# A change to a kernel

A Trainium2 kernel in raw Bass. Each change is traced through the code before it is run; then its result is given, and at the end why.

## The inputs

From the reference program:

~~~python
D_MODEL = 1024
BATCH = 1
SEQ = 512
DEPTH = 2
WINDOWS = (128, 512, 2048)
DILATIONS = (1, 4, 16)
N_GROUPS = 3
HEADS_PER_GROUP = 8
HEAD_DIM = 128
N_ATTN_HEADS = N_GROUPS * HEADS_PER_GROUP
ATTN_OUT_WIDTH = HEADS_PER_GROUP * HEAD_DIM
QKV_WIDTH = N_GROUPS * 3 * HEADS_PER_GROUP * HEAD_DIM
NUM_BUCKETS = 32
MAX_DISTANCE = 2048
LRU_WIDTH = D_MODEL
LRU_BLOCKS = 4
LRU_BLOCK_WIDTH = LRU_WIDTH // LRU_BLOCKS
LRU_CONV_WIDTH = 4
LRU_C = 8.0
D_FF = 3 * D_MODEL
FFN_CONV_WIDTH = 3
RMS_EPS = 1e-6
NEG_INF = -1e30
N_ATTN_LAYERS = (DEPTH + 1) // 2
N_LRU_LAYERS = DEPTH // 2
HEAD_DIM_2 = 64
Q_BLOCK = 128
ROPE_THETA = 10000.0
EPS = 1e-6
NSA_HEADS = 8
NSA_KV_GROUPS = 2
NSA_CMP_LEN = 32
NSA_CMP_STRIDE = 16
NSA_CMP_HIDDEN = 128
NSA_SEL_LEN = 64
NSA_SEL_TOPK = 16
NSA_WINDOW = 512
FORCE_SCORE = 1e9
NSA_WIDTH = NSA_HEADS * HEAD_DIM_2
NSA_KV_WIDTH = NSA_KV_GROUPS * HEAD_DIM_2
FOX_HEADS = 8
FOX_WIDTH = FOX_HEADS * HEAD_DIM_2
MEM_LEN = 256
MEM_HEADS = 4
N_BRANCH = 3
def setup_inputs(seed=0):
    out = dict(first_inputs(seed))
    for name, value in second_inputs(seed + 1).items():
        if name != "x":
            out[name + "_2"] = value
    return out
def setup_inputs(seed=0):
    import zlib
    import numpy as np
    out = dict(_drawn_inputs(seed))
    spreads = {}
    factors = {'lru_ga_b': 8.0,
     'lru_gx_b': 8.0,
     'mem_2': 2.729,
     'norm_g_2': 6.051,
     'mem_norm_g_2': 8.0,
     'nsa_q_norm_2': 8.0,
     'nsa_k_norm_2': 8.0,
     'cmp_pe_k_2': 8.0,
     'cmp_w1_k_2': 3.739,
     'cmp_w2_k_2': 3.663,
     'cmp_pe_v_2': 8.0,
     'fox_q_norm_2': 8.0,
     'fox_k_norm_2': 8.0,
     'mem_q_norm_2': 8.0,
     'mem_k_norm_2': 8.0}
    for name, (base, spread) in spreads.items():
        noise = np.random.default_rng([zlib.crc32(name.encode()), seed]).standard_normal(out[name].shape)
        drawn = base * np.exp(spread * noise) if base else spread * noise
        out[name] = __import__('jax').numpy.asarray(drawn.astype(out[name].dtype))
    for name, factor in factors.items():
        out[name] = (out[name] * factor).astype(out[name].dtype)
    return out
~~~

## The kernel

This version passes the check below. Parts that the changes do not touch are left out, as marked.

~~~python
from contextlib import ExitStack
import numpy as np
import concourse.bass as bass
from concourse import mybir
F32 = mybir.dt.float32
F32R = mybir.dt.float32r
BF16 = mybir.dt.bfloat16
I32 = mybir.dt.int32
ACT = mybir.ActivationFunctionType
ALU = mybir.AluOpType
AX_X = mybir.AxisListType.X
P = 128
T = 512
D = 1024
DC = D // P
TT = T // P
FC = 3 * D // P
NEG = -1.0e30
SLOTS = 3
EPS = 1e-6
# ... lines 21 to 24 left out
HD = 64
M = 256
MT = M // P
CMP_L, CMP_S = 32, 16
NC = T // CMP_S - 1
LAYER_COLS = 2 * DC + 9 + 2 * CMP_L + P + HD
C_NORM, C_MEMNORM, C_GAINS, C_PE, C_W2 = 0, DC, 2 * DC, 2 * DC + 9, 2 * DC + 9 + 2 * CMP_L
G_NSA_Q, G_CMP_K, G_SEL_K, G_WIN_K, G_FOX_Q, G_FOX_K, G_MEM_Q, G_MEM_K, G_FOX_BIAS = range(9)
# ... lines 33 to 38 stand in the diff
    def __init__(self, sem):
        self.sem, self.n, self.value, self.counted, self.engine = sem, 0, {}, False, None
    def on(self, instruction, key=None, by=1):
        instruction.then_inc(self.sem, by)
        if not self.counted:
            assert self.engine in (None, instruction.name), "events of one semaphore come from one engine"
            self.engine = instruction.name
        self.n += by
        self.value[key] = self.n
        return self.sem, self.n
    def __getitem__(self, key):
        return self.sem, self.value[key] if self.counted else 1
class Signals:
    def __init__(self, nc, ctx):
        self.every = []
        def new(name):
            self.every.append(Signal(ctx.enter_context(nc.semaphore(name))))
            return self.every[-1]
        self.unit_loaded = [new(f"unit_loaded_{s}") for s in range(SLOTS)]
        self.gains_loaded, self.ident_loaded = new("gains_loaded"), new("ident_loaded")
        self.x_loaded = [new(f"x_loaded_{k}") for k in range(DC // 2)]
        self.lru_loaded, self.taps_loaded = new("lru_cols_loaded"), new("taps_loaded")
        self.bias_loaded = [new(f"bias_loaded_{s}") for s in range(2)]
        self.consts_loaded = new("consts_loaded")
        self.w1_loaded, self.mem_loaded = new("cmp_w1_loaded"), new("mem_loaded")
        self.out_stored = new("out_stored")
        self.unit_hi, self.unit_split, self.post_added = new("unit_hi_done"), new("unit_split"), new("post_added")
        self.unit_multiplied = new("unit_multiplied")
        self.tokens_summed, self.factor_spread = new("tokens_summed"), new("factor_spread")
        self.logits_ready, self.turned = new("logits_ready"), new("turned")
        self.weighted, self.rows_turned = new("values_weighted"), new("rows_turned")
        self.rotated, self.compressed = new("rotated"), new("compressed")
        self.hi_done, self.squared = new("hi_done"), new("squared")
        self.wide_ready, self.bank_copied = new("factor_wide_ready"), new("bank_copied")
        self.exponentials, self.turned_out = new("exponentials_done"), new("turned_copied_out")
        self.rows_out, self.act_step = new("rows_copied_out"), new("function_applied")
        self.forget_biased = new("forget_biased")
        self.ones_set = new("ones_set")
        self.lo_done, self.factor_found = new("lo_done"), new("factor_found")
        self.evicted, self.residual_added = new("bank_evicted"), new("residual_added")
        self.squares_added, self.dve_step = new("squares_added"), new("vector_step_done")
        self.biased, self.maximum, self.normalized = new("logits_biased"), new("maximum_found"), new("rows_normalized")
        self.stored, self.roped = new("output_stored"), new("roped")
        self.prepared, self.gate_rows, self.short_turned_out = new("layer_prepared"), new("gate_rows_ready"), new("short_turned_copied_out")
        self.sums_read, self.gated = new("group_sums_read"), new("output_gated")
        self.widened = new("factor_widened")
class Counting:
    def __init__(self, name):
        self.name = name
    def op(self, *args, **kw):
# ... lines 89 to 96 left out
    def take(self, name, shape, dt=F32):
        size = 2 if dt == BF16 else 4
        for n in shape[1:]:
            size *= n
        step = 512 if size >= 512 else 32
        self.at = -(-self.at // step) * step
        t = self.nc.alloc_sbuf_tensor_at(name, shape, dt, offset=self.at)
        self.at += -(-size // 32) * 32
        return t
class Factor:
    def __init__(self, area, name, n_tiles=TT, heads=False):
        self.by_token = area.take(f"{name}_by_token", [P, TT])
        self.wide = area.take(f"{name}_wide", [P, n_tiles * P])
# ... lines 110 to 116 stand in the diff
        self.n_tiles, self.n, self.banks, self.heads = n_tiles, n_tiles * P, banks, heads
        self.wide = r.wide[:, 0:n_tiles * P]
    def head_factor(self, heads):
        r, w = self.r, self.n_tiles * heads
        return (r.by_token if heads == 1 else r.by_head)[:, 0:w], r.by_square[heads][:, 0:w]
class Core:
    def __init__(self, nc, ctx, t):
        self.nc, self.t, self.s = nc, t, Signals(nc, ctx)
        self.bank = [ctx.enter_context(nc.psum_tensor(f"bank{b}", [P, T], F32)) for b in range(8)]
        a = Area(nc, 1152)
        self.w_raw = [a.take(f"w_raw{s}", [P, D]) for s in range(SLOTS)]
# ... lines 128 to 134 stand in the diff
        self.block_one(a.at)
        self.block_two(a.at)
        self.u = 0
    def block_one(self, at):
# ... lines 139 to 143 left out
        self.r = Factor(a, "factor")
# ... lines 145 to 150 left out
        self.v = [[a.take(f"v{s}{g}", [P, TT, P]) for g in range(GROUPS)] for s in range(2)]
# ... lines 152 to 167 left out
    def block_two(self, at):
        right = Area(self.nc, 219648)
        self.kk = right.take("consts", [P, CONST_COLS])
        self.cols = right.take("both_layers_cols", [P, 2, LAYER_COLS])
# ... lines 172 to 179 left out
        self.xw = flat[:, CMP_L * P:CMP_L * (P + 2 * NC)].rearrange("p (l n) -> p l n", l=CMP_L)
# ... lines 181 to 184 left out
        self.sel_v, self.win_v = a.take("sel_v", [P, TT, P]), a.take("win_v", [P, TT, P])
        self.mem_k, self.mem_v = a.take("mem_k", [P, 4, M]), a.take("mem_v", [P, MT, T])
        self.cmp_k = [a.take(f"cmp_k{j}", [P, NC]) for j in range(2)]
        self.at_st = [a.take(f"at_st{j}", [P, 6]) for j in range(6)]
        self.cmp_v = a.take("cmp_v", [NC, P])
        self.gate = a.take("gate_rows", [P, TT, 32])
        self.fox_base, self.fox_rhs = a.take("fox_base", [P, T], BF16), a.take("fox_rhs", [P, T], BF16)
        self.nsa_scale, self.nsa_minus = a.take("nsa_scale", [P, 8 * TT]), a.take("nsa_minus", [P, 8 * TT])
        self.mem_scale, self.mem_minus = a.take("mem_scale", [P, 4 * TT]), a.take("mem_minus", [P, 4 * TT])
# ... lines 194 to 196 left out
        work = a.at
# ... lines 198 to 201 left out
        assert a.at == work
        self.ep_sq = [a.take(f"ep_sq{j}", [P, T]) for j in range(2)]
        self.ep_vt = [a.take(f"ep_vt{j}", [P, T]) for j in range(2)]
# ... lines 205 to 211 stand in the diff
        self.ep_wide = [Area(self.nc, a.at).take("ep_wide0", [P, T]), Area(self.nc, ropes).take("ep_wide1", [P, T])]
        self.mem_sq = [a.take(f"mem_square{j}", [P, M]) for j in range(2)]
        self.mem_r = Factor(a, "mem_factor", MT, heads=True)
# ... lines 215 to 221 stand in the diff
        self.ml, self.mh, self.mem = a.take("mem_lo", [P, DC, M], F32R), a.take("mem_hi", [P, DC, M], F32R), a.take("mem_in", [P, DC, M])
        a = Area(self.nc, 195072)
        self.z_sq = [a.take(f"z_square{j}", [P, T]) for j in range(DC)]
# ... lines 225 to 231 left out
        a = Area(self.nc, work)
        self.at_p = [a.take(f"at_p{j}", [P, T]) for j in range(3)]
        self.at_pt = [a.take(f"at_pt{j}", [P, T]) for j in range(3)]
        self.o_rows = [[a.take(f"o_rows{s}{j}", [P, TT, P]) for j in range(3)] for s in range(2)]
# ... lines 236 to 254 left out
    def memory_norm(self, layer):
        return Norm(("mem", layer), self.mem, self.cols[:, layer, C_MEMNORM:C_MEMNORM + DC], self.mh, self.ml, self.mem_sq, self.mem_r,
                    MT, banks=(4, 4), heads=True)
# ... lines 258 to 261 left out
    for layer in range(2):
# ... lines 263 to 267 left out
    for layer in range(2):
# ... lines 269 to 274 left out
def pe_unit(pe, c, key, jobs):
# ... lines 276 to 278 left out
    for out, tiles, start, stop in jobs:
        for n, (tile, rh, rl) in enumerate(tiles):
# ... lines 281 to 283 left out
            last = pe.matmul(out, lo[:, w], rh, start=False, stop=stop and n == len(tiles) - 1)
# ... lines 285 to 291 left out
def pe_together(pe, c, keys, outs, hi, lo, ready):
    first = c.u
    assert c.order[first:first + len(keys)] == keys
    for k in range(DC):
# ... lines 296 to 298 left out
        for u, out in enumerate(outs):
            if k == 0:
                pe.wait_ge(*c.s.unit_split[first + u])
# ... lines 302 to 304 left out
            last = pe.matmul(out, wl[:, w], hi[:, k, :], start=False, stop=k == DC - 1)
# ... lines 306 to 308 left out
def pe_sum_tokens(pe, c, bank, sq, n_tiles, first, last, key):
    for t in range(n_tiles):
        m = pe.matmul(bank[:, t:t + 1], sq[:, t * P:t * P + P], c.ones[:, 0:1], start=first and t == 0, stop=last, skip_group_check=True)
    c.s.tokens_summed.on(m, key)
def pe_spread(pe, c, bank, r, n_tiles, key):
    for t in range(n_tiles):
        m = pe.matmul(bank[:, t * P:t * P + P], r[:, t:t + 1].to_broadcast([P, P]), c.ident[:, :], is_transpose=True)
    c.s.factor_spread.on(m, key)
def pe_norm_sum(pe, c, z, k):
    pe.wait_ge(*c.s.squared[z.name, k])
    pe_sum_tokens(pe, c, c.bank[z.banks[0]], z.sq[k % len(z.sq)], z.n_tiles, k == 0, k == DC - 1, (z.name, k))
def pe_norm_spread(pe, c, z):
    pe.wait_ge(*c.s.factor_found[z.name])
    pe_spread(pe, c, c.bank[z.banks[1]], z.r.by_token, z.n_tiles, z.name)
# ... lines 323 to 331 left out
    pe.wait_ge(*c.s.wide_ready[z.name])
def pe_post_begin(pe, c, name):
    pe.wait_ge(*c.s.squares_added[name, DC - 1])
# ... lines 335 to 341 stand in the diff
        act.wait_ge(*c.s.tokens_summed[z.name, k - len(z.sq)])
    c.s.squared.on(act.activation(z.sq[k % len(z.sq)][:, 0:z.n], z.src[:, k, :], ACT.Square), (z.name, k))
def act_norm_wide(act, c, z):
    act.wait_ge(*c.s.factor_spread[z.name])
    c.s.wide_ready.on(act.activation(z.wide, c.bank[z.banks[1]][:, 0:z.n], ACT.Copy), z.name)
def dve_norm_chunk(dve, c, z, k):
# ... lines 348 to 383 stand in the diff
    dve.wait_ge(*c.s.factor_found[z.name])
    c.s.dve_step.on(dve.tensor_tensor(r.by_square[1][:, 0:n], r.by_token[:, 0:n], r.by_token[:, 0:n], ALU.mult))
    d = c.s.dve_step.on(dve.tensor_copy(r.by_head[:, 0:2 * n].rearrange("p (t h) -> p t h", h=2), r.by_token[:, 0:n].unsqueeze(2).to_broadcast([P, n, 2])))
    dve.wait_ge(*d)
# ... lines 388 to 395 stand in the diff
    c.s.dve_step.on(dve.scalar_tensor_tensor(c.sq[k % 2][:, :], c.y[:, k, :], gain[:, k:k + 1], c.bank[6][:, :], ALU.mult, ALU.mult), (name, k))
def dve_post_chunk(dve, c, name, gain, k):
# ... lines 398 to 401 left out
def pool_post(pool, c, name):
    for k in range(DC):
        pool.wait_ge(*c.s.dve_step[name, k])
        c.s.post_added.on(pool.tensor_tensor(c.x[:, k, :], c.x[:, k, :], c.sq[k % 2][:, :], ALU.add), (name, k))
# ... lines 406 to 410 left out
def dve_norm_start(dve, c, z, post=None, gain=None):
    if post:
        dve_post_begin(dve, c, post, gain)
    for k in range(DC + 1):
        if post and k < DC:
            dve_post_chunk(dve, c, post, gain, k)
# ... lines 417 to 424 stand in the diff
        if n >= len(banks):
            pe.wait_ge(*c.s.bank_copied[name, n - len(banks)])
        for q in range(pieces):
            if ready and n == begun and ready(q):
                pe.wait_ge(*ready(q))
            pe_project(pe, c, keys[n * pieces + q], c.bank[banks[n % len(banks)]][:, :], hi, lo, q * DC, q == 0, q == pieces - 1)
def act_out(act, c, name, keys, banks, pieces=1):
    for n in range(DC):
        b = c.bank[banks[n % len(banks)]]
# ... lines 434 to 438 left out
def dve_out(dve, c, name):
    d = c.s.dve_step.on(dve.memset(c.acc[:, :], 0.0))
    for n in range(DC):
        dve.wait_ge(*d)
        dve.wait_ge(*c.s.squared[name, n])
        d = c.s.squares_added.on(dve.tensor_tensor(c.acc[:, :], c.acc[:, :], c.sq[n % 2][:, :], ALU.add), (name, n))
def residues(ap):
    return ap.rearrange("p (u r) -> p r u", r=DIL)
def in_order(ap, kind, g):
    return ap.rearrange("p (a b) -> p a b", a=TT) if g == 0 and kind != "q" else residues(ap)
# ... lines 449 to 468 left out
def pe_values_one(pe, c, a, r):
# ... lines 470 to 474 left out
    rows = [c.v[s][0][:, j, :] for j in range(TT)] + [c.v[s][1][:, r, :], c.v[s][2][:, r, :]]
# ... lines 476 to 536 left out
def act_attention_one(act, c, z):
    for h in range(HEADS):
# ... lines 539 to 542 left out
        for j in range(9):
            if h == 0 and j == 0:
                act_norm_start(act, c, z, lambda k: c.s.x_loaded[k // 2]["all"])
            if h == HEADS - 1 and j == 0:
                act.wait_ge(*c.s.prepared["decay"])
# ... lines 548 to 595 left out
def dve_attention_one(dve, c, z):
    scale = float(P) ** -0.5
# ... lines 598 to 600 left out
        for j, (kind, g) in enumerate(KINDS):
# ... lines 602 to 635 left out
    c.s.act_step.on(act.activation(e, e, ACT.Exp, scale=-1.0), name)
def dve_log_sigmoid(dve, c, out, v, w, name, key):
    e, z2, p = w
    step = c.s.dve_step
# ... lines 640 to 687 left out
def act_ffn(act, c, layer, z, post):
    act_norm_start(act, c, z, lambda k: c.s.post_added[post, k])
    for n in range(FC):
# ... lines 691 to 699 left out
        act.wait_ge(*c.s.dve_step["gated", layer, n])
# ... lines 701 to 707 left out
def dve_ffn(dve, c, layer, z, post, post_gain):
# ... lines 709 to 725 left out
        c.s.dve_step.on(dve.tensor_tensor(c.cv[s][:, :], c.cg[s][:, :], c.cv[s][:, :], ALU.mult), ("gated", layer, n))
        dve.wait_ge(*c.s.hi_done["hid", layer, n])
        c.s.lo_done.on(dve.tensor_tensor(c.hid_lo[:, n, :], c.cv[s][:, :], c.hid_hi[:, n, :].bitcast(F32), ALU.subtract), ("hid", layer, n))
    if layer == 1:
        dve.wait_ge(*c.s.consts_loaded["cols", 1])
# ... lines 731 to 733 left out
def pe_lru(pe, c, z, post):
# ... lines 735 to 739 left out
    for b in range(4):
        banks = [c.bank[4 * ((b + 1) % 2) + q] for q in range(4)]
# ... lines 742 to 759 left out
def act_lru(act, c, z, post):
# ... lines 761 to 768 left out
    cols = c.lru[:, 0:64].rearrange("p (n k) -> p k n", k=8)
    for b in range(4):
        banks = [c.bank[4 * ((b + 1) % 2) + q] for q in range(4)]
# ... lines 772 to 791 left out
    for ch in range(DC):
        act.wait_ge(*c.s.dve_step["gated", ch])
# ... lines 794 to 803 left out
    step = c.s.dve_step
# ... lines 805 to 843 left out
        step.on(dve.tensor_tensor(c.xb[:, ch, :], c.xb[:, ch, :], c.th[:, ch, :], ALU.mult), ("gated", ch))
# ... lines 845 to 848 left out
    def __init__(self, m, kind, dst, gain=None, heads=2, memory=False):
        self.m, self.kind, self.dst, self.gain, self.heads, self.memory = m, kind, dst, gain, heads, memory
        self.n = M if memory else T
        self.tiles = self.n // P
        self.turn, self.group, self.at = 0, None, None
class Group:
    def __init__(self, c, which, every, col):
        self.of = [every[m] for m in which]
        self.heads, self.tiles, self.memory = self.of[0].heads, self.of[0].tiles, self.of[0].memory
        self.w, self.last, self.col = self.heads * self.tiles, which[-1], col
        self.cols = self.w * len(which)
        self.r = c.group_r[col // 64][:, 0:self.cols]
        for i, s in enumerate(self.of):
            s.group, s.at = self, i * self.w
def slots(c):
    out = [("key", c.kc[0][:, :]), ("value", c.kc[1][:, :]), ("gates", None)]
    out += [("k", c.sel_k[0][:, :], G_SEL_K), ("k", c.win_k[0][:, :], G_WIN_K)]
    out += [("q", c.nsa_q[:, n, :], G_NSA_Q) for n in range(4)]
    out += [("rows", c.sel_v[:, :, :]), ("rows", c.win_v[:, :, :])]
    for n in range(4):
        for m in (2 * n, 2 * n + 1):
            if m < 4:
                out.append(("k", c.mem_k[:, m, :], G_MEM_K, 1, True))
            else:
                out.append(("rows", c.mem_v[:, :, (m - 4) * P:(m - 3) * P], None, 2, True))
# ... lines 874 to 876 left out
    out += [("rows", c.fox_v[:, :, n * P:(n + 1) * P]) for n in range(4)]
    out = [Slot(m, *s) for m, s in enumerate(out)]
    for i, s in enumerate([s for s in out if s.kind in ("q", "k")]):
        s.turn = i
    for i, s in enumerate([s for s in out if s.kind == "rows"]):
        s.turn = i
    groups = [Group(c, which, out, 64 * i) for i, which in
# ... lines 884 to 890 stand in the diff
    if s and s.kind in ("q", "k"):
        yield "sums", s
    if m in groups:
        yield "factors", groups[m]
    if m in SPREAD:
        yield "spread", every[SPREAD[m]]
    if m in ROPE:
# ... lines 898 to 905 stand in the diff
def pe_free(pe, c, b):
    if c.free[b]:
        pe.wait_ge(*c.free[b])
def pe_projections(pe, c, layer):
    z, zm = c.layer_norm(layer), c.memory_norm(layer)
    every, groups = slots(c)
    compressed, memory = pe_compressed(pe, c, layer), pe_memory(pe, c, zm)
    c.free = {b: None for b in range(8)}
    pe_norm_start(pe, c, z, [("z", layer, m) for m in range(3)])
    for m in range(SLOTS_TWO + 1):
        if m < SLOTS_TWO:
            s = every[m]
# ... lines 918 to 922 left out
                hi, lo = (zm.hi, zm.lo) if s.memory else (z.hi, z.lo)
                pe_project(pe, c, ("z", layer, m), c.bank[m % 4][:, 0:s.n], hi, lo)
# ... lines 925 to 931 stand in the diff
def pe_later(pe, c, layer, what, s):
    if what == "sums":
        pe.wait_ge(*c.s.squared["ep", layer, s.m])
        pe_free(pe, c, 7)
        rhs = c.kk[:, K_HALF:K_HALF + 2] if s.heads == 2 else c.ones[:, 0:1]
        for t in range(s.tiles):
            col = s.group.col + s.at + t * s.heads
            m = pe.matmul(c.bank[7][:, col:col + s.heads], c.ep_sq[s.turn % 2][:, t * P:t * P + P], rhs, start=t == 0, stop=True, skip_group_check=True)
        c.s.tokens_summed.on(m, ("ep", layer, s.m))
    elif what == "factors":
        c.free[7] = c.s.sums_read[layer, s.last]
    elif what == "spread":
        pe.wait_ge(*(c.s.widened[layer, s.m] if s.heads == 2 else c.s.factor_found["ep", layer, s.group.last]))
        pe_free(pe, c, 6)
        for t in range(s.tiles):
            r = c.ep_wide[s.m % 2][:, t * P:t * P + P] if s.heads == 2 else s.group.r[:, s.at + t:s.at + t + 1].to_broadcast([P, P])
            m = pe.matmul(c.bank[6][:, t * P:t * P + P], r, c.ident[:, :], is_transpose=True)
        c.s.factor_spread.on(m, ("ep", layer, s.m))
        c.free[6] = c.s.stored["ep", layer, s.m]
    elif what == "rope":
        pe.wait_ge(*(c.s.stored["ep", layer, s.m] if s.kind == "k" else c.s.bank_copied["z", layer, s.m] if s.kind == "q" else c.s.evicted["z", layer, s.m]))
        pe_free(pe, c, 5)
        c.s.rotated.on(pe.matmul(c.bank[5][:, :], c.kk[:, K_ROT:K_ROT + P], s.dst, start=True, stop=True), (layer, s.m))
        c.free[5] = c.s.dve_step["rot", layer, s.m]
    elif what == "turn":
        pe.wait_ge(*c.s.evicted["z", layer, s.m])
        pe_free(pe, c, 4)
        for t in range(s.tiles):
            m = pe.matmul(c.bank[4][:, t * P:t * P + P], c.ep_vt[s.turn % 2][:, t * P:t * P + P], c.ident[:, :], is_transpose=True)
        c.s.rows_turned.on(m, (layer, s.m))
        c.free[4] = c.s.rows_out[layer, s.m]
    elif what == "gates":
        pe.wait_ge(*c.s.act_step["gates", layer])
        pe_free(pe, c, 4)
        for t in range(TT):
            m = pe.matmul(c.bank[4][:, t * 32:t * 32 + 32], c.gs[0:32, t * P:t * P + P], c.ident[0:32, 0:32], is_transpose=True)
        c.s.rows_turned.on(m, (layer, s.m))
        c.free[4] = c.s.gate_rows[layer]
def act_projections(act, c, layer):
    z, zm = c.layer_norm(layer), c.memory_norm(layer)
    every, groups = slots(c)
# ... lines 973 to 979 left out
    for m in range(SLOTS_TWO + 1):
        for what, s in later(every, groups, m):
            if what == "turn":
                act.wait_ge(*c.s.rows_turned[layer, s.m])
# ... lines 984 to 990 stand in the diff
        if m == 9:
            act.wait_ge(*c.s.forget_biased[layer])
            act_log_sigmoid(act, c, c.fw[0][F_ROW:P, :], c.fr[F_ROW:P, :], ("forget", layer))
        if m < SLOTS_TWO:
            act_epilogue(act, c, layer, every[m], every)
def act_widen(act, c, layer, s):
    act.wait_ge(*c.s.factor_found["ep", layer, s.group.last])
    if s.m >= 25:
        act.wait_ge(*c.s.factor_spread["ep", layer, s.m - 2])
    r = s.group.r[:, s.at:s.at + s.group.w]
    c.s.widened.on(act.activation(c.ep_wide[s.m % 2][:, :].rearrange("p (h d) -> p h d", d=HD), r.unsqueeze(2).to_broadcast([P, 2 * s.tiles, HD]), ACT.Copy), (layer, s.m))
def act_epilogue(act, c, layer, s, every):
    bank = c.bank[s.m % 4]
    if s.kind in ("q", "k"):
        act.wait_ge(*c.s.unit_multiplied["z", layer, s.m])
        gain = c.cols[:, layer, C_GAINS + s.gain:C_GAINS + s.gain + 1]
        c.s.bank_copied.on(act.activation(s.dst, bank[:, 0:s.n], ACT.Copy, scale=gain), ("z", layer, s.m))
        if s.turn >= 2:
            act.wait_ge(*c.s.tokens_summed["ep", layer, two_turns_back(every, s).m])
        c.s.squared.on(act.activation(c.ep_sq[s.turn % 2][:, 0:s.n], bank[:, 0:s.n], ACT.Square), ("ep", layer, s.m))
    elif s.kind == "gates":
        act.wait_ge(*c.s.evicted["z", layer, s.m])
        c.s.act_step.on(act.activation(c.gs[0:32, :], c.gs[0:32, :], ACT.Tanh, scale=0.5), ("gates", layer))
        bias = c.cols[F_ROW:P, layer, C_GAINS + G_FOX_BIAS:C_GAINS + G_FOX_BIAS + 1]
        c.s.forget_biased.on(act.activation(c.fr[F_ROW:P, :], c.fr[F_ROW:P, :], ACT.Identity, bias=bias), layer)
def dve_projections(dve, c, layer):
    z, zm = c.layer_norm(layer), c.memory_norm(layer)
    every, groups = slots(c)
    compressed, memory, forget = dve_compressed(dve, c, layer), dve_memory(dve, c, layer, zm), dve_forget(dve, c, layer)
    if layer == 0:
# ... lines 1021 to 1036 stand in the diff
        if m >= 9:
            next(forget, None)
            next(forget, None)
        if m < SLOTS_TWO:
            dve_epilogue(dve, c, layer, every[m], every, zm if every[m].memory else z)
# ... lines 1042 to 1049 left out
def dve_epilogue(dve, c, layer, s, every, z):
    bank = c.bank[s.m % 4]
    if s.kind in ("q", "k"):
        return
    dve.wait_ge(*c.s.unit_multiplied["z", layer, s.m])
    if s.kind == "rows":
        if s.turn >= 2:
            dve.wait_ge(*c.s.rows_turned[layer, two_turns_back(every, s).m])
        last = dve.tensor_tensor(c.ep_vt[s.turn % 2][:, 0:s.n], bank[:, 0:s.n], z.wide, ALU.mult)
    elif s.kind == "gates":
        dve.tensor_tensor(c.gs[0:32, :], bank[0:32, :], z.wide[0:32, :], ALU.mult)
        last = dve.tensor_tensor(c.fr[F_ROW:P, :], bank[F_ROW:P, :], z.wide[F_ROW:P, :], ALU.mult)
    else:
        last = dve.tensor_tensor(s.dst, bank[:, :], z.wide, ALU.mult)
    c.s.evicted.on(last, ("z", layer, s.m))
def dve_later(dve, c, layer, what, s, z):
    if what == "factors":
        dve_group_factors(dve, c, layer, s, z)
    elif what == "spread":
        dve.wait_ge(*c.s.factor_spread["ep", layer, s.m])
        dve.wait_ge(*c.s.bank_copied["z", layer, s.m])
        c.s.stored.on(dve.tensor_tensor(s.dst, s.dst, c.bank[6][:, 0:s.n], ALU.mult), ("ep", layer, s.m))
    elif what == "rope":
# ... lines 1073 to 1078 left out
        if s.kind == "k":
            first, second = (c.sel_k, c.win_k)[s.m - 3]
            dve.memset(second[0:HD, :], 0.0)
            dve.memset(first[HD:P, :], 0.0)
            dve.tensor_tensor(second[HD:P, :], c.ep_rope[0][HD:P, :], c.ep_rope[1][HD:P, :], ALU.add)
            c.s.roped.on(dve.tensor_tensor(first[0:HD, :], c.ep_rope[0][0:HD, :], c.ep_rope[1][0:HD, :], ALU.add), (layer, s.m))
        else:
            c.s.roped.on(dve.tensor_tensor(s.dst, c.ep_rope[0][:, :], c.ep_rope[1][:, :], ALU.add), (layer, s.m))
    elif what == "gates":
        dve.wait_ge(*c.s.rows_turned[layer, s.m])
        c.s.gate_rows.on(dve.tensor_scalar(c.gate[:, :, :], c.bank[4][:, 0:TT * 32].rearrange("p (t n) -> p t n", n=32), 0.5, 0.5, ALU.mult, ALU.add), layer)
def dve_group_factors(dve, c, layer, g, z):
    step, count = c.s.dve_step, len(g.of)
    dve.wait_ge(*c.s.tokens_summed["ep", layer, g.last])
    dve.wait_ge(*c.s.prepared[z.name])
# ... lines 1094 to 1100 stand in the diff
    dve.wait_ge(*d)
    d = step.on(dve.tensor_scalar(a.bitcast(I32), m.bitcast(I32), 1, None, ALU.logical_shift_right))
    dve.wait_ge(*d)
# ... lines 1104 to 1124 stand in the diff
    for k in range(1, DC):
        if k == 1:
            pe_free(pe, c, 4)
# ... lines 1128 to 1133 left out
    c.free[4] = c.s.wide_ready[z.name]
def act_memory(act, c, z):
    _, layer = z.name
# ... lines 1137 to 1158 left out
def pe_compress(pe, c, layer, which):
    yield
    b = c.bank[5]
    pe.wait_ge(*c.s.prepared["xw", layer, which])
# ... lines 1163 to 1168 left out
def pe_compressed(pe, c, layer):
    cb, w2 = c.bank[5], c.cols[:, layer, C_W2:C_W2 + P + HD]
    yield from pe_compress(pe, c, layer, 0)
    pe.wait_ge(*c.s.dve_step["cmp", layer, 0])
    c.s.compressed.on(pe.matmul(cb[:, 0:2 * NC], w2[:, 0:P], c.hid[:, :], start=True, stop=True), (layer, "keys"))
    c.free[5] = c.s.squared["cmp", layer]
    yield
    pe.wait_ge(*c.s.squared["cmp", layer])
    pe_free(pe, c, 7)
    c.s.tokens_summed.on(pe.matmul(c.bank[7][0:NC, T - 2:T], c.cmp_sq[:, :], c.kk[:, K_HALF:K_HALF + 2], start=True, stop=True, skip_group_check=True), ("cmp", layer))
    c.free[7] = c.s.factor_found["cmp", layer]
    yield
    pe.wait_ge(*c.s.prepared["cmp_wide", layer])
    pe_free(pe, c, 6)
    c.s.factor_spread.on(pe.matmul(c.bank[6][:, 0:NC], c.cmp_wide[:, :], c.ident[0:NC, 0:NC], is_transpose=True), ("cmp", layer))
    c.free[6] = c.s.stored["cmp", layer]
    yield from pe_compress(pe, c, layer, 1)
    pe.wait_ge(*c.s.dve_step["cmp", layer, 1])
# ... lines 1187 to 1189 left out
    c.free[5] = c.s.bank_copied["cmp", layer]
def act_compress(act, c, layer, which):
# ... lines 1192 to 1195 left out
    if which:
        act.wait_ge(*c.s.dve_step["cmp", layer, 0])
# ... lines 1198 to 1200 left out
def act_compressed(act, c, layer):
# ... lines 1202 to 1206 left out
    for g in range(2):
        rows = slice(g * HD, (g + 1) * HD)
# ... lines 1209 to 1215 left out
    c.s.bank_copied.on(act.activation(c.cmp_v[:, :], cb[0:NC, 0:P], ACT.Copy), ("cmp", layer))
def dve_compress(dve, c, layer, which):
# ... lines 1218 to 1224 left out
    for g in range(2):
        rows = slice(g * HD, (g + 1) * HD)
        for half in range(2):
            x = c.kc[which][rows, half * CMP_S:half * CMP_S + NC * CMP_S].rearrange("p (n l) -> p l n", l=CMP_S)
            e = c.cols[rows, layer, pe_col + half * CMP_S:pe_col + (half + 1) * CMP_S].unsqueeze(2).to_broadcast([HD, CMP_S, NC])
            m = dve.tensor_tensor(c.xw[rows, half * CMP_S:(half + 1) * CMP_S, g * NC:(g + 1) * NC], x, e, ALU.add)
    c.s.prepared.on(m, ("xw", layer, which))
    yield
    yield
    dve.wait_ge(*c.s.act_step["cmp", layer, which])
    c.s.dve_step.on(dve.scalar_tensor_tensor(c.hid[:, :], c.hid_tanh[:, :], 1.0, c.hid[:, :], ALU.add, ALU.mult), ("cmp", layer, which))
def dve_compressed(dve, c, layer):
# ... lines 1237 to 1246 stand in the diff
    gain = c.cols[:, layer, C_GAINS + G_CMP_K:C_GAINS + G_CMP_K + 1]
    for g in range(2):
        rows = slice(g * HD, (g + 1) * HD)
        dve.memset(c.cmp_k[1 - g][rows, :], 0.0)
        d = dve.scalar_tensor_tensor(c.cmp_k[g][rows, :], c.cmp_raw[rows, :], gain[rows, :], c.bank[6][rows, 0:NC], ALU.mult, ALU.mult)
    c.s.stored.on(d, ("cmp", layer))
    yield from dve_compress(dve, c, layer, 1)
def dve_forget(dve, c, layer):
    k, w, parts, step = c.kk, c.fw, c.parts, c.s.dve_step
# ... lines 1256 to 1263 left out
    d = step.on(dve.tensor_tensor_scan(rest[lo, :], w[0][lo, :], raw[lo, :], 0.0, ALU.mult, ALU.add))
# ... lines 1265 to 1294 left out
        self.layer, self.n, self.i, self.j, self.kind = layer, n, i, j, kind
# ... lines 1296 to 1298 left out
        self.rows, self.tiles = min(self.keys, P), (self.keys + P - 1) // P
# ... lines 1300 to 1328 left out
def pe_attend(pe, c, layer):
    z, tasks = c.layer_norm(layer), tasks_of(layer)
    pe.wait_ge(*c.s.roped[layer, 8])
    pe.wait_ge(*c.s.stored["cmp", layer])
# ... lines 1333 to 1339 left out
        n, step = divmod(now, CHUNK)
# ... lines 1341 to 1345 left out
        if n and step in BACK:
# ... lines 1347 to 1352 left out
def pe_back(pe, c, layer, n, j, b):
    pe.wait_ge(*c.s.stored["rows", layer, n, j])
# ... lines 1355 to 1358 left out
    c.free[b] = c.s.gated["back", layer, n, j]
def pe_logits(pe, c, t):
    b, q, i, j, last = c.bank[t.index % 3], t.q, t.i, t.j, slice(t.i * P, (t.i + 1) * P)
# ... lines 1362 to 1368 left out
    elif t.kind == "fox":
        pe.wait_ge(*c.s.stored["ep", t.layer, 24 + 2 * t.n])
# ... lines 1371 to 1388 left out
    c.free[u] = c.s.turned_out[t.t]
def pe_output(pe, c, t):
    u = 5 + t.index % 2
    o, pt, values = c.bank[u][:, 0:t.width], c.at_pt[t.index % 3], values_of(c, t)
    if t.index == 0:
        pe.wait_ge(*c.s.bank_copied["cmp", t.layer])
# ... lines 1395 to 1401 left out
    c.free[u] = c.s.stored[t.t]
def act_attend(act, c, layer):
    tasks = tasks_of(layer)
    for now in range(STEPS):
# ... lines 1406 to 1411 left out
        if now < TASKS:
# ... lines 1413 to 1417 left out
            c.s.exponentials.on(act.activation(c.at_p[t.index % 3][:, 0:t.keys], c.bank[t.index % 3][:, 0:t.keys], ACT.Exp,
                                               scale=exp_scale(c, t), bias=st[:, 1:2], accum_out=st[:, 2:3]), t.t)
        n, step = divmod(now, CHUNK)
# ... lines 1421 to 1424 left out
        if n and step in BACK_HI:
            j = BACK_HI[step]
            act.wait_ge(*c.s.gated["back", layer, n - 1, j])
            c.s.hi_done.on(act.activation(c.o_hi[j][:, n - 1, :], c.o_all[:, n - 1 + 4 * j, :], ACT.Copy), ("back", layer, n - 1, j))
def act_stage(act, c, layer, n, tasks):
    if n:
        act.wait_ge(*c.s.logits_ready[tasks[CHUNK * n - 3].t])
    else:
        act.wait_ge(*c.s.prepared["fox_blank", layer])
    act.wait_ge(*c.s.stored["ep", layer, 23 + 2 * n])
# ... lines 1435 to 1444 left out
def exp_scale(c, t):
    if t.kind == "fox":
        return HD ** -0.5
    col = t.n * TT + t.i if t.kind == "mem" else (t.n * TT + t.i) * 2 + t.j
    return (c.mem_scale if t.kind == "mem" else c.nsa_scale)[:, col:col + 1]
def minus_scale(c, t):
    if t.kind == "fox":
        return -HD ** -0.5
    col = t.n * TT + t.i if t.kind == "mem" else (t.n * TT + t.i) * 2 + t.j
    return (c.mem_minus if t.kind == "mem" else c.nsa_minus)[:, col:col + 1]
def dve_attend(dve, c, layer):
    z, step, tasks = c.layer_norm(layer), c.s.dve_step, tasks_of(layer)
    dve.wait_ge(*step["nsa_scale", layer])
    dve.wait_ge(*step["mem_scale", layer])
    dve.memset(c.fq[0][HD:P, :], 0.0)
    c.s.prepared.on(dve.memset(c.fq[1][0:HD, :], 0.0), ("fox_blank", layer))
    for now in range(STEPS):
# ... lines 1462 to 1481 left out
        if 0 <= now - 1 < TASKS:
# ... lines 1483 to 1485 left out
            if a.which is not None:
                dve.wait_ge(*d)
                col = 3 * a.n + 12 * a.j + a.which
                step.on(dve.tensor_scalar(sa[:, 5:6], sa[:, 4:5], c.gate[:, a.i, col:col + 1], None, ALU.mult), ("factor", a.t))
# ... lines 1490 to 1513 left out
def dve_store(dve, c, t):
    st, o = c.at_st[t.index % 6], c.bank[5 + t.index % 2][:, 0:t.width]
    kind = {"fox": 1, "mem": 2}.get(t.kind, 0)
    out = c.o_rows[t.n % 2][kind][:, t.i, t.j * HD:t.j * HD + t.width]
    factor = st[:, 4:5] if t.which is None else st[:, 5:6]
    dve.wait_ge(*c.s.weighted[t.t])
    dve.wait_ge(*c.s.dve_step["factor", t.t])
    if t.n >= 2 and t.kind in ("cmp", "fox", "mem"):
        dve.wait_ge(*c.s.rows_turned["back", t.layer, t.n - 2, kind])
    if t.kind in ("sel", "win"):
# ... lines 1524 to 1532 left out
    c.free[j] = c.s.evicted["merge", layer, i, j]
W_OUT_BANKS = (4, 5, 2, 3)
def pe_merge(pe, c, layer):
    z = c.layer_norm(layer)
    for i in range(4):
# ... lines 1538 to 1540 left out
        for br in range(3):
            banks = [(6 + 2 * br + e) % 8 for e in range(2)]
# ... lines 1543 to 1583 left out
def dve_merge(dve, c, layer):
    z, g, step = c.layer_norm(layer), [b[:, :] for b in c.g], c.s.dve_step
    for i in range(4):
        for j in range(6):
            dve.wait_ge(*c.s.unit_multiplied["merge", layer, i, j])
            if i:
                dve.wait_ge(*(c.s.lo_done["merge", layer, i - 1, j // 3] if j % 3 == 0 else step["add", layer, i - 1, j]))
# ... lines 1591 to 1599 left out
                    d = step.on(dve.tensor_tensor(g[3 * e], g[3 * e], g[j], ALU.add), ("add", layer, i, j))
# ... lines 1601 to 1612 left out
def pe_program(pe, c):
# ... lines 1614 to 1622 left out
    pe.wait_ge(*c.s.prepared["masks"])
    for layer in range(2):
# ... lines 1625 to 1627 left out
def act_program(act, c):
# ... lines 1629 to 1642 left out
    act.wait_ge(*c.s.consts_loaded["cols", 1])
    for layer in range(2):
# ... lines 1645 to 1657 left out
    for layer in range(2):
# ... lines 1659 to 1661 left out
def pool_program(pool, c):
    begins = {("up", 0, 0, 0): "attn_out", ("lru_in", 0): ("down", 0), ("up", 1, 0, 0): "lru_out", ("z", 0, 0): ("down", 1)}
    post = {c.order.index(key) + SLOTS - 1: name for key, name in begins.items()}
    for u in range(len(c.order)):
# ... lines 1666 to 1671 left out
        for quarter in range(4):
            w = slice(quarter * D // 4, (quarter + 1) * D // 4)
            last = pool.tensor_tensor(c.w_lo[s][:, w], c.w_raw[s][:, w], c.w_hi[s][:, w].bitcast(F32), ALU.subtract)
# ... lines 1675 to 1699 left out
def _bias_rows(rel_bias):
    u = np.arange(P)
    out = np.empty((HEADS, P, DIL * T + 2 * P), np.float32)
    def put(lo, m, valid, dil, g):
        rows = rel_bias[_bucket(np.clip(m, 0, P) * dil)]
# ... lines 1705 to 1721 left out
def _layout_one(i):
# ... lines 1723 to 1732 left out
    gates = np.stack([f["lru_ga_w"][0], f["lru_gx_w"][0]])
    gates = gates.reshape(2, 4, 2, P, 2, P).transpose(1, 3, 0, 4, 2, 5).reshape(4, P, D)
# ... lines 1735 to 1740 left out
    for layer in range(2):
# ... lines 1742 to 1751 left out
def _layout_two(i):
# ... lines 1753 to 1755 left out
    parts, cols, w1 = [], [], []
    for layer in range(2):
# ... lines 1758 to 1768 left out
        both = [np.concatenate([merge[:, 2 * n], merge[:, 2 * n + 1], br[n]]) for n in range(4)]
# ... lines 1770 to 1825 left out
~~~

## The check

Each version is built for the chip and then run in the instruction-level simulator with its race detector on. The run must end, and the outputs must be finite and agree with the reference within bounds. A version can fail by a data race, a semaphore race, a deadlock, NaN or inf, wrong values, a read of memory that it has not written, or a refusal by the build. The simulator fills memory that was never written with NaN and refuses most reads of bytes that still belong to an earlier tile.

## Change 1, to the kernel above

~~~diff
--- before.py
+++ after.py
@@ -33,6 +33,7 @@
 K_COS, K_SIN, K_ROT, K_MASK, K_CMASK, K_HALF, K_SEL, K_PART = 0, T, 2 * T, 2 * T + P, 2 * T + 2 * P, 2 * T + 3 * P, 2 * T + 3 * P + 2, 2 * T + 3 * P + 10
 CONST_COLS = K_PART + 3
 F_ROW = 64
+WORK, GROUP_WORK = 16, 320
 FREE = 195072 - 2048
 N_COLS = 8 * 8
 class Signal:
@@ -110,7 +111,6 @@
         if heads:
             self.by_head = area.take(f"{name}_by_head", [P, 2 * TT])
             self.by_square = {h: area.take(f"{name}_square{h}", [P, h * TT]) for h in (1, 2)}
-        self.tmp = [area.take(f"{name}_tmp{j}", [P, TT]) for j in range(2)]
 class Norm:
     def __init__(self, name, src, gain, hi, lo, sq, r, n_tiles=TT, banks=(7, 6), heads=False):
         self.name, self.src, self.gain, self.hi, self.lo, self.sq, self.r = name, src, gain, hi, lo, sq, r
@@ -128,7 +128,7 @@
         self.w_hi = [a.take(f"w_hi{s}", [P, D], F32R) for s in range(SLOTS)]
         self.w_lo = [a.take(f"w_lo{s}", [P, D], F32R) for s in range(SLOTS)]
         self.x = a.take("x_res", [P, DC, T])
-        self.narrow = [a.take(f"narrow{j}", [P, 8]) for j in range(3)]
+        self.narrow = a.take("narrow", [P, 8])
         self.ident, self.ones = a.take("ident", [P, P]), a.take("ones", [P, P])
         self.gains = a.take("gains", [P, N_COLS])
         self.lru, self.taps = a.take("lru_cols", [P, 72]), a.take("taps", [P, 16 * FC])
@@ -205,7 +205,7 @@
         ropes = a.at
         self.ep_rope = [a.take(f"ep_rope{j}", [P, T]) for j in range(2)]
         self.group_r = [a.take(f"group_r{j}", [P, 64]) for j in range(5)]
-        self.group_m, self.group_a = a.take("group_m", [P, 64]), a.take("group_a", [P, 64])
+        self.group_root = a.take("group_root", [P, 64])
         self.hid_tanh = a.take("cmp_hidden_tanh", [P, 2 * NC])
         self.fw += [a.take(f"forget_work{j}", [P, T]) for j in (1, 2)]
         a.at = -(-a.at // 512) * 512
@@ -215,7 +215,7 @@
         self.hid = a.take("cmp_hidden", [P, 2 * NC])
         self.parts = [a.take(f"fox_part{j}", [P, T], BF16) for j in range(3)]
         self.cmp_raw, self.cmp_sq = a.take("cmp_raw", [P, NC]), a.take("cmp_squares", [P, NC])
-        self.cmp_nar = [a.take(f"cmp_nar{j}", [NC, 2]) for j in range(3)]
+        self.cmp_nar = a.take("cmp_nar", [NC, 2])
         self.cmp_wide = a.take("cmp_wide", [NC, P])
         assert a.at <= 195072, a.at
         a = Area(self.nc, 195072)
@@ -335,7 +335,7 @@
     pe.wait_ge(*c.s.bank_copied[name, DC - 1])
     pe_sum_tokens(pe, c, c.bank[7], c.acc, TT, True, True, ("post", name))
     pe.wait_ge(*c.s.factor_found["post", name])
-    pe_spread(pe, c, c.bank[6], c.narrow[0], TT, ("post", name))
+    pe_spread(pe, c, c.bank[6], c.narrow, TT, ("post", name))
 def act_norm_chunk(act, c, z, k):
     c.s.hi_done.on(act.activation(z.hi[:, k, :], z.src[:, k, :], ACT.Copy, scale=z.gain[:, k:k + 1]), (z.name, k))
     if k >= len(z.sq):
@@ -348,36 +348,31 @@
     dve.wait_ge(*c.s.hi_done[z.name, k])
     c.s.lo_done.on(dve.scalar_tensor_tensor(z.lo[:, k, :], z.src[:, k, :], z.gain[:, k:k + 1], z.hi[:, k, :].bitcast(F32),
                                             ALU.mult, ALU.subtract), (z.name, k))
-def dve_rsqrt(dve, c, r, ss, tmp, scale, factor=None):
-    m, a = tmp
+def dve_rsqrt(dve, c, r, ss, work, scale):
+    m, a = work
     step = c.s.dve_step
-    if factor is None:
-        d = step.on(dve.tensor_scalar(m, ss, scale, EPS, ALU.mult, ALU.add))
-    else:
-        d = step.on(dve.scalar_tensor_tensor(m, ss, scale, factor[1], ALU.mult, ALU.mult))
-        dve.wait_ge(*d)
-        d = step.on(dve.tensor_scalar(m, m, EPS, None, ALU.add))
+    d = step.on(dve.tensor_scalar(m, ss, scale, EPS, ALU.mult, ALU.add))
     dve.wait_ge(*d)
     d = step.on(dve.tensor_scalar(a.bitcast(I32), m.bitcast(I32), 1, None, ALU.logical_shift_right))
     dve.wait_ge(*d)
     d = step.on(dve.tensor_scalar(r.bitcast(I32), a.bitcast(I32), -1.0, float(0x5F3759DF), ALU.mult, ALU.add))
     for turn in range(3):
         dve.wait_ge(*d)
-        d = step.on(dve.tensor_tensor(a, r, r, ALU.mult))
+        d = step.on(dve.tensor_tensor(a, m, r, ALU.mult))
         dve.wait_ge(*d)
-        d = step.on(dve.scalar_tensor_tensor(a, a, -0.5, m, ALU.mult, ALU.mult))
+        d = step.on(dve.scalar_tensor_tensor(a, a, -0.5, r, ALU.mult, ALU.mult))
         dve.wait_ge(*d)
         last = dve.scalar_tensor_tensor(r, a, 1.5, r, ALU.add, ALU.mult)
-        if turn < 2 or factor is not None:
+        if turn < 2:
             d = step.on(last)
-    if factor is not None:
-        dve.wait_ge(*d)
-        last = dve.tensor_tensor(r, r, factor[0], ALU.mult)
     return last
+def bank_columns(bank, first, n, rows=P):
+    return [bank[0:rows, first + j * n:first + (j + 1) * n] for j in range(2)]
 def dve_norm_factor(dve, c, z):
     dve.wait_ge(*c.s.tokens_summed[z.name, DC - 1])
     n, r = z.n_tiles, z.r
-    found = dve_rsqrt(dve, c, r.by_token[:, 0:n], c.bank[z.banks[0]][:, 0:n], [a[:, 0:n] for a in r.tmp], 1.0 / D)
+    b = c.bank[z.banks[0]]
+    found = dve_rsqrt(dve, c, r.by_token[:, 0:n], b[:, 0:n], bank_columns(b, WORK, n), 1.0 / D)
     c.s.factor_found.on(found, z.name)
 def dve_norm_heads(dve, c, z):
     n, r = z.n_tiles, z.r
@@ -388,8 +383,8 @@
     c.s.prepared.on(dve.tensor_tensor(r.by_square[2][:, 0:2 * n], r.by_head[:, 0:2 * n], r.by_head[:, 0:2 * n], ALU.mult), z.name)
 def dve_post_begin(dve, c, name, gain):
     dve.wait_ge(*c.s.tokens_summed["post", name])
-    r, m, a = [b[:, 0:TT] for b in c.narrow]
-    c.s.factor_found.on(dve_rsqrt(dve, c, r, c.bank[7][:, 0:TT], (m, a), 1.0 / D), ("post", name))
+    b = c.bank[7]
+    c.s.factor_found.on(dve_rsqrt(dve, c, c.narrow[:, 0:TT], b[:, 0:TT], bank_columns(b, WORK, TT), 1.0 / D), ("post", name))
     dve.wait_ge(*c.s.factor_spread["post", name])
     dve_post_scale(dve, c, name, gain, 0)
 def dve_post_scale(dve, c, name, gain, k):
@@ -417,8 +412,6 @@
         if k >= 1:
             dve_norm_chunk(dve, c, z, k - 1)
     dve_norm_factor(dve, c, z)
-    if z.heads:
-        dve_norm_heads(dve, c, z)
     dve.wait_ge(*c.s.wide_ready[z.name])
 def pe_out(pe, c, name, keys, hi, lo, banks, pieces=1, ready=None, begun=0):
     for n in range(begun, DC):
@@ -884,7 +877,7 @@
               enumerate(([3, 4, 5, 6, 7, 8], [11, 12, 14, 15], [13, 16, 19, 22], [23, 24, 25, 26], [27, 28, 29, 30]))]
     return out, {g.last + 1: g for g in groups}
 SPREAD = {10: 3, 11: 4, 17: 11, 18: 12, 19: 14, 20: 15, 28: 23, 29: 24, 30: 25, 31: 26, 32: 27, 33: 28, 34: 29, 35: 30}
-ROPE = {1: 0, 11: 3, 12: 4, 13: 5, 14: 6, 15: 7, 16: 8}
+ROPE = {3: 0, 12: 3, 13: 4, 23: 5, 24: 6, 25: 7, 26: 8}
 SLOTS_TWO = 35
 def later(every, groups, m):
     s = every[m - 1] if 1 <= m <= SLOTS_TWO else None
@@ -898,8 +891,8 @@
         yield "rope", every[ROPE[m]]
     if s and s.kind == "rows":
         yield "turn", s
-    if s and s.kind == "gates":
-        yield "gates", s
+    if m == 4:
+        yield "gates", every[2]
 def two_turns_back(every, s):
     kinds = ("rows",) if s.kind == "rows" else ("q", "k")
     return [x for x in every if x.kind in kinds and x.turn == s.turn - 2][0]
@@ -925,7 +918,7 @@
             c.free[m % 4] = c.s.squared["ep", layer, m] if s.kind in ("q", "k") else c.s.evicted["z", layer, m]
         for what, s in later(every, groups, m):
             pe_later(pe, c, layer, what, s)
-        if m >= 3:
+        if m >= 4:
             next(compressed, None)
             next(memory, None)
             next(memory, None)
@@ -984,7 +977,7 @@
                 c.s.rows_out.on(act.activation(s.dst, c.bank[4][:, 0:s.n].rearrange("p (t n) -> p t n", n=P), ACT.Copy), (layer, s.m))
             if what == "spread" and s.heads == 2:
                 act_widen(act, c, layer, s)
-        if m >= 3:
+        if m >= 4:
             next(compressed, None)
             next(memory, None)
             next(memory, None)
@@ -1021,16 +1014,17 @@
         dve_norm_start(dve, c, z, ("down", 1), c.gain(3, 1))
     else:
         dve_norm_factor(dve, c, z)
-        dve_norm_heads(dve, c, z)
         dve.wait_ge(*c.s.wide_ready[z.name])
     for m in range(SLOTS_TWO + 1):
         for what, s in later(every, groups, m):
             dve_later(dve, c, layer, what, s, zm if s.memory else z)
+        if m == 3:
+            dve_norm_heads(dve, c, z)
         if m == 2:
             c.s.dve_step.on(dve.memset(c.xw[:, :, :], 0.0), ("blank", layer))
         if m == 8:
             dve_forget_blank(dve, c)
-        if m >= 3:
+        if m >= 4:
             next(compressed, None)
             next(memory, None)
             next(memory, None)
@@ -1094,7 +1088,7 @@
     def split(ap):
         return ap.rearrange("p (s w) -> p s w", w=g.w)
     f, f2 = (a.unsqueeze(1).to_broadcast([P, count, g.w]) for a in z.head_factor(g.heads))
-    m, a, r = c.group_m[:, 0:g.cols], c.group_a[:, 0:g.cols], g.r
+    (m, a), r = bank_columns(c.bank[7], GROUP_WORK, g.cols), c.group_root[:, 0:g.cols]
     d = c.s.sums_read.on(dve.scalar_tensor_tensor(split(m), split(c.bank[7][:, g.col:g.col + g.cols]), g.heads / P, f2, ALU.mult, ALU.mult), (layer, g.last))
     dve.wait_ge(*d)
     d = step.on(dve.tensor_scalar(m, m, EPS, None, ALU.add))
@@ -1104,21 +1098,17 @@
     d = step.on(dve.tensor_scalar(r.bitcast(I32), a.bitcast(I32), -1.0, float(0x5F3759DF), ALU.mult, ALU.add))
     for _ in range(3):
         dve.wait_ge(*d)
-        d = step.on(dve.tensor_tensor(a, r, r, ALU.mult))
+        d = step.on(dve.tensor_tensor(a, m, r, ALU.mult))
         dve.wait_ge(*d)
-        d = step.on(dve.scalar_tensor_tensor(a, a, -0.5, m, ALU.mult, ALU.mult))
+        d = step.on(dve.scalar_tensor_tensor(a, a, -0.5, r, ALU.mult, ALU.mult))
         dve.wait_ge(*d)
         d = step.on(dve.scalar_tensor_tensor(r, a, 1.5, r, ALU.add, ALU.mult))
     dve.wait_ge(*d)
-    d = c.s.factor_found.on(dve.tensor_tensor(split(r), split(r), f, ALU.mult), ("ep", layer, g.last))
-    if g.last == 8:
-        dve.wait_ge(*d)
-        dve.tensor_scalar(c.nsa_scale[:, :], r[:, 2 * g.w:], HD ** -0.5, None, ALU.mult)
-        step.on(dve.tensor_scalar(c.nsa_minus[:, :], r[:, 2 * g.w:], -HD ** -0.5, None, ALU.mult), ("nsa_scale", layer))
-    if g.last == 22:
-        dve.wait_ge(*d)
-        dve.tensor_scalar(c.mem_scale[:, :], r, P ** -0.5, None, ALU.mult)
-        step.on(dve.tensor_scalar(c.mem_minus[:, :], r, -P ** -0.5, None, ALU.mult), ("mem_scale", layer))
+    c.s.factor_found.on(dve.tensor_tensor(split(g.r), split(r), f, ALU.mult), ("ep", layer, g.last))
+    if g.last in (8, 22):
+        name, scale, minus, first, by = {8: ("nsa_scale", c.nsa_scale, c.nsa_minus, 2, HD ** -0.5), 22: ("mem_scale", c.mem_scale, c.mem_minus, 0, P ** -0.5)}[g.last]
+        dve.scalar_tensor_tensor(split(scale[:, :]), split(r)[:, first:, :], by, f[:, first:, :], ALU.mult, ALU.mult)
+        step.on(dve.scalar_tensor_tensor(split(minus[:, :]), split(r)[:, first:, :], -by, f[:, first:, :], ALU.mult, ALU.mult), (name, layer))
 def pe_memory(pe, c, z):
     yield
     yield
@@ -1237,10 +1227,9 @@
     yield from dve_compress(dve, c, layer, 0)
     yield
     dve.wait_ge(*c.s.tokens_summed["cmp", layer])
-    nar = [a[:, :] for a in c.cmp_nar]
-    d = c.s.factor_found.on(dve_rsqrt(dve, c, nar[0], c.bank[7][0:NC, T - 2:T], nar[1:], 1.0 / HD), ("cmp", layer))
-    dve.wait_ge(*d)
-    c.s.prepared.on(dve.tensor_copy(c.cmp_wide[:, :].rearrange("p (h d) -> p h d", d=HD), nar[0].unsqueeze(2).to_broadcast([NC, 2, HD])), ("cmp_wide", layer))
+    d = c.s.factor_found.on(dve_rsqrt(dve, c, c.cmp_nar[:, :], c.bank[7][0:NC, T - 2:T], bank_columns(c.bank[7], T - 8, 2, NC), 1.0 / HD), ("cmp", layer))
+    dve.wait_ge(*d)
+    c.s.prepared.on(dve.tensor_copy(c.cmp_wide[:, :].rearrange("p (h d) -> p h d", d=HD), c.cmp_nar[:, :].unsqueeze(2).to_broadcast([NC, 2, HD])), ("cmp_wide", layer))
     yield
     dve.wait_ge(*c.s.factor_spread["cmp", layer])
     dve.wait_ge(*c.s.squared["cmp", layer])
~~~

### Trace

1. The hunks, in order.
 - Constants `WORK, GROUP_WORK = 16, 320`: column offsets in a PSUM bank.
 - `Factor.tmp` removed. `narrow` becomes one [P, 8] tile and `pe_post_begin` reads it.
 - `group_m` and `group_a` give way to `group_root` [P, 64]. `cmp_nar` becomes one tile.
 - `dve_rsqrt`: the `factor` path goes. The Newton step becomes a = m*r, a = -0.5*a*r, r = (a+1.5)*r. `bank_columns` cuts two work ranges out of a bank.
 - `dve_norm_factor` works in `z.banks[0]`, `dve_post_begin` in bank 7, the cmp factor in bank 7 columns 504..508.
 - `dve_norm_heads` moves to m == 3. ROPE slots move. Gates move to m == 4. The generators start at m >= 4.
 - `dve_group_factors`: m and a in bank 7 from column 320, r in `group_root`, result in `g.r`, scales computed from r and f.

2. Operand legality. Does any DVE instruction take two PSUM tensors? The Trainium skill's PSUM page says the second of two PSUM inputs reads as zeros. `tensor_tensor(a, m, r)` has m in PSUM and r in SBUF. `(a, a, -0.5, r)` and `(r, a, 1.5, r)` each have one PSUM input. The first group op reads bank 7 and f2 (SBUF), and the shift reads m only. That explains the new Newton order. All writes are 4 bytes wide. Legal.

3. Newton value. a = m*r, then -0.5*m*r*r, then r*(1.5 - 0.5*m*r*r): the same iteration. Every dependent pair keeps `dve.wait_ge(*d)`. The only caller of the `factor` form that shows is none after the diff. Values hold.

4. Column overlap. Group columns are 64*i plus at most 48 for group 0, 32 for groups 3 and 4; the highest end is 256+32 = 288. Work is 320..320+2*48 = 416. Cmp work is 504..506 and 506..508, its sums 510..512. Norm work is 16..24, sums 0..4. No bytes overlap while live.

5. Scales. Group 8 has w = 2*4 = 8 and count 6. `split(r)[:, 2:, :]` is [P, 4, 8], `nsa_scale` is 32 columns = [P, 4, 8], and f sliced by 2 gives [P, 4, 8]. Group 22 has w = 4 and count 4, so 16 columns, the width of `mem_scale`. Each is r*f*by, as before. Both ops read r, complete by the `dve.wait_ge(*d)` before `factor_found`. Closed.

6. `dve_norm_heads` at m == 3. Its product `prepared[z.name]` is awaited in `dve_group_factors`, first at m = 9 on the same DVE queue. It comes earlier, so there is no deadlock there. The memory norm's heads call lies in left-out lines of `dve_memory`.

7. ROPE against `ep_wide1`, which sits at `ropes`, the address of `ep_rope0`. Slot 3 is widened into `ep_wide[1]` at m = 10, and its DVE "spread" waits `factor_spread` for slot 3 before the rope at m = 12 writes there. Slots 5..8 rope at 23..26. Slot 23 widens at m = 28 after `factor_found["ep", layer, 26]`, which DVE issues at m = 27, behind rope 8; DVE is strict FIFO by the Trainium skill's TensorE page, and the waits inside the chain put completion later. Closed. `pe_attend` waits `roped[layer, 8]`, so the later q ropes are still covered.

8. Slot 0 ropes at m = 3, and the compressed generators start at m = 4 on PE, ACT and DVE alike. The K ropes shift from 11, 12 to 12, 13 by the same one trip. Gates at m = 4 come before the first `next(memory)`, and `pe_free(pe, c, 4)` at k == 1 then waits `gate_rows`. Turns on bank 4 begin at m = 10; the memory yields partly lie in left-out lines, but two per trip from m = 4 appear to finish before that.

9. Bank ownership in norm and post. The DVE chain on bank 7 (or 4 for memory) ends with `factor_found`, and PE's `pe_norm_spread` or `pe_post_begin` waits it before going on. For cmp, `c.free[7] = c.s.factor_found["cmp", layer]` covers the whole chain. All closed.

10. Bank ownership in groups. Does the same hold? PE does `c.free[7] = c.s.sums_read[layer, s.last]` at "factors". On DVE, `sums_read` is attached to the first op only. Before the change that was the last touch of bank 7 by the chain. Now the EPS add, the shift, the magic-constant op and nine Newton ops follow on bank 7 columns 320 and up. So bank 7 is released while DVE still works in it.

11. Is another wait in the way? First group (last 8): factors at m = 9, the next group sum is slot 11 at m = 12. At m = 10 PE "spread" of slot 3 waits `widened`, which ACT gives after `factor_found` 8. Ordered.

12. Second group (last 15): factors at m = 16. At m = 17 PE projects slot 17 into bank 1, whose free is `squared` of slot 13, an ACT event. Then `later(17)` yields "sums" for slot 16 before "spread" for 11. That sum waits `squared["ep", layer, 16]` (ACT, which needs `unit_multiplied` and an earlier `tokens_summed`) and `pe_free(7)` = `sums_read[layer, 15]`. None of these needs the DVE chain to have ended. `factor_found` 15 is awaited by PE only at slot 11's spread, after the matmuls into bank 7. So the PE write to bank 7, all partitions, and DVE's reads and writes of m and a in bank 7 are unordered.

13. Third group (last 22): factors at m = 23. PE's rope of slot 5 at m = 23 waits `bank_copied` 5 and bank 5's older release, neither behind this chain. At m = 24 the sum of slot 23 comes first, and the wait for `rot` 5 comes after it. Unordered too. Fourth group (last 26): the sum of slot 27 at m = 28 precedes the spread of 23. Unordered as well.

14. Do disjoint columns save it? The Trainium skill's PSUM page says that TensorE writing and VectorE accessing one bank and quadrant at once collide even at disjoint columns, and to guard by bank. What lies between is one projection: the matmuls of slot 17 at 256 columns against about a dozen dependent DVE ops. That is timing, not a dependency, and the margin for slot 17 is thin. A detector that looks only at bytes would see nothing, and on a lucky schedule the values stay right.

15. Weighing. Values, shapes, aliases and waits elsewhere hold. The fault is the early `sums_read` release of bank 7, met first at group 15, slot 16, and repeated twice per layer after that. The forecast is an unordered PSUM bank access between TensorE and VectorE; what remains open is whether the check orders by bank or by bytes.

Verdict before the run: it fails with a data race (chance of passing: 35 in 100).

### Result

The version failed with a data race.

~~~text
PsumBankConflict: PSUM bank conflict (core 0): PE WRITE(bank7) and the earlier DVE WRITE(bank7) both use PSUM bank 7, partitions 0-31, and nothing orders them: the earlier instruction is DVE instruction #1159 and engine PE is only synchronized with DVE instructions through #1155.
Prior Instruction I-27588 : DVE TensorTensor wait:S[vector_step_done]>=607 out=[dt.float32@bank7_set+328:[[512, 128], [1, 8]]] in=[dt.float32@bank7_set+320:[[512, 128], [1, 8]], dt.float32@group_root_182_set:[[64, 128], [1, 8]]] op=AluOpType.mult  update:S[vector_step_done]++1
Current Instruction I-12946 :  PE Matmult wait:S[group_sums_read]>=2 out=[dt.float32@bank7_set+132:[[512, 128], [1, 1]]] in=[dt.float32@ones_61_set:[[128, 128], [1, 1]], dt.float32@ep_sq1_172_set:[[512, 128], [1, 128]]] start_tensor_calc=True stop_tensor_calc=True tile_size=(128, 128) tile_position=(0, 0) 
~~~

## Trying a fix

Steps 10 and 12 found it. DVE #1155 gives `sums_read`, and PE's `>=2` covers only that. DVE #1159 is the first Newton product, writing `a` at 328 for group 15. PE's column 132 is slot 16's sum. Bank 7 must stay held until that chain ends.

~~~diff
--- before.py
+++ after.py
@@ -933,5 +933,5 @@
         c.s.tokens_summed.on(m, ("ep", layer, s.m))
     elif what == "factors":
-        c.free[7] = c.s.sums_read[layer, s.last]
+        c.free[7] = c.s.factor_found["ep", layer, s.last]
     elif what == "spread":
         pe.wait_ge(*(c.s.widened[layer, s.m] if s.heads == 2 else c.s.factor_found["ep", layer, s.group.last]))
~~~

`factor_found` is attached behind a wait for the last Newton step, so every bank 7 access of the group chain precedes it, for all five groups. DVE needs nothing from the sum that PE now holds back, so no cycle appears, and the counts of both signals stay the same. The compressed keys already release bank 7 this way. What remains is a second fault in the moved ropes, gates or generators, partly in left-out lines. Chance of passing: 82 in 100.

The patched version passed the check.

The run confirms that releasing bank 7 at `factor_found` orders the group chain before PE's next sum, and that the moved ropes, gates and generators hide no second fault that the check sees; the patched version was not run on a chip. The patch cures the fault. It gives up the overlap of PE's next sum in bank 7 with the chain (slot 16's sum, after the chain of group 15), of which only the overlap with the final multiply, which stays in SBUF, could have been kept. `sums_read` now serves only as DVE's own step.

## Why change 1 failed

The deciding rule comes from the message and from the Trainium skill's PSUM page: two engines must not meet in one bank and quadrant, even at disjoint columns. Before the change `m` and `a` lay in SBUF, so `sums_read` marked the chain's last access to bank 7. If the two overlap on a chip, `PSUM_COLLISION` is raised, and VectorE reads can be wrong and its writes dropped. Harm on a chip is therefore possible, but was not run there.

The trace in hindsight. Steps 10 and 12 decided it, down to the slot, and they hold, as do the column ranges of step 4.

Step 14's doubt, bank or bytes, is settled: the message reports disjoint columns as one bank conflict. Step 13's later cases, slots 23 and 27, were not reached by the failing run; the patched version orders them through the same `factor_found` release.

Step 11 tested only the spread of slot 3 and left out the cmp sum in bank 7, whose timing rests partly on left-out lines. Step 8 rested on unseen memory yields ("appear to finish"), and step 6 on left-out lines of `dve_memory`; the patched version passed with both as they were.

To carry over. When scratch moves from SBUF into a PSUM bank, check that the scratch accesses are ordered against every other engine's accesses to the same bank and quadrant, even where the columns are disjoint. The event that releases the bank can do this if it is attached at or after the last scratch access, and so can another wait, as in step 11 for the sum of slot 11.
